# A change to a kernel

A Trainium2 kernel in Tile. Each change is traced through the code before it is run; then its result is given, and at the end why.

## The inputs

From the reference program:

~~~python
D_MODEL = 1024
BATCH = 1
SEQ = 512
DEPTH = 2
N_A_LAYERS = max(1, DEPTH // 2)
N_B_LAYERS = DEPTH - N_A_LAYERS
DIFF_HEADS = 8
DIFF_QK_DIM = 64
DIFF_V_DIM = 2 * DIFF_QK_DIM
T5_BUCKETS = 32
T5_MAX_DISTANCE = 128
MLA_HEADS = 16
MLA_QK_NOPE = 128
MLA_QK_ROPE = 64
MLA_V_DIM = 128
MLA_Q_LORA = 512
MLA_KV_LORA = 256
ROPE_BASE = 10000.0
D_FF = 2816
CONV_WIDTH = 3
PLE_DIM = 256
Q_BLOCK = 128
RMS_EPS = 1e-6
NEG_INF = -1e30
POS_OFFSET_MAX = 1024
DEPTH_2 = 1
HEAD_DIM = 64
NSA_HEADS = 8
NSA_KV_HEADS = 2
NSA_GROUP = NSA_HEADS // NSA_KV_HEADS
CMP_BLOCK = 32
CMP_STRIDE = 16
CMP_HIDDEN = 256
SLC_BLOCK = 64
N_SELECT = 16
WINDOW = 512
NSA_Q_BLOCK = 64
N_BRANCH = 3
CONV_CHANNELS = 256
CONV_WIDTH_2 = 31
GLA_HEADS = 4
GLA_KEY_DIM = 128
GLA_VALUE_DIM = 256
GLA_GATE_RANK = 16
GLA_TAU = 16.0
GLA_CHUNK = 64
REL_BUCKETS = 32
REL_MAX_DIST = 128
D_FF_2 = -(-8 * D_MODEL // (3 * 256)) * 256
EPS = 1e-6
NEG = -1e30
BIG = 1e30
D_IN = sum(IN_SPLITS)
def setup_inputs(seed=0):
    out = dict(first_inputs(seed))
    for name, value in second_inputs(seed + 1).items():
        if name != "x":
            out[name + "_2"] = value
    return out
def setup_inputs(seed=0):
    import zlib
    import numpy as np
    out = dict(_drawn_inputs(seed))
    spreads = {}
    factors = {'a_lam_k1': 8.0,
     'a_lam_q2': 8.0,
     'kv_norm': 4.376,
     'ckv_norm': 4.806,
     'k_nope_norm': 8.0,
     'k_pe_norm': 8.0,
     'b_cq_norm': 8.0,
     'b_q_nope_norm': 8.0,
     'b_q_pe_norm': 8.0,
     'ffn_conv_b': 3.396,
     'ple_norm': 5.78,
     'mix_norm_g_2': 2.68,
     'cmp_pos_k_2': 8.0,
     'cmp_w1_k_2': 3.303,
     'cmp_b1_k_2': 64.0,
     'cmp_w2_k_2': 3.269,
     'cmp_pos_v_2': 15.627,
     'cmp_b1_v_2': 64.0,
     'conv_b_2': 23.45,
     'conv_ln_g_2': 22.548,
     'conv_ln_b_2': 64.0,
     'gla_b_alpha_2': 8.0,
     'gla_norm_g_2': 7.083,
     'ple_norm_g_2': 200.0,
     'ffn_norm_g_2': 8.0,
     'p_2': 3.754,
     'ple_w_gate_2': 5.343,
     'ple_w_proj_2': 3.758}
    for name, (base, spread) in spreads.items():
        noise = np.random.default_rng([zlib.crc32(name.encode()), seed]).standard_normal(out[name].shape)
        drawn = base * np.exp(spread * noise) if base else spread * noise
        out[name] = jnp.asarray(drawn.astype(out[name].dtype))
    for name, factor in factors.items():
        out[name] = (out[name] * factor).astype(out[name].dtype)
    return out
~~~

## The kernel

This version passes the check below. Parts that the changes do not touch are left out, as marked.

~~~python
import heapq
import math
from contextlib import ExitStack, contextmanager
import numpy as np
import concourse.bass as bass
import concourse.tile as tile
from concourse import mybir
from concourse.masks import make_identity
from concourse._compat import with_exitstack
F32 = mybir.dt.float32
F32R = mybir.dt.float32r
I32 = mybir.dt.int32
# ... lines 13 to 62 left out
    def add(self, gen, rank=1):
        self.n += 1
        self.threads.append([rank, self.n, gen, None])
        self.threads.sort(key=lambda j: (j[0], j[1]))
# ... lines 67 to 75 left out
                if isinstance(w, float):
                    wake = min(wake, w)
            if nxt is None:
                assert wake < math.inf, "threads wait for each other"
                self.now = wake
                continue
            self.end = self.now
            try:
                nxt[3] = next(nxt[2])
            except StopIteration:
                self.threads.remove(nxt)
class Engine:
    def __init__(self, od, raw, fixed, word):
        self.od, self.raw, self.fixed, self.word, self.busy = od, raw, fixed, word, []
    def slot(self, start, cost):
        self.busy = [b for b in self.busy if b[1] > self.od.now]
        for i, (a, b) in enumerate(self.busy):
            if start + cost <= a:
                break
            start = max(start, b)
        self.busy.append((start, start + cost))
        self.busy.sort()
        return start + cost
    def __getattr__(self, name):
        fn, od = getattr(self.raw, name), self.od
        if "dma" in name:
            return fn
        def issue(*args, **kw):
            out = [kw["out"] if "out" in kw else args[0]] + ([kw["accum_out"]] if "accum_out" in kw else [])
            aps = [a for a in (*args, *kw.values()) if isinstance(a, bass.AP)]
            n = max(math.prod(a.shape[1:]) for a in aps)
            start = max([od.now] + [od.ready.get(a.tensor.name, 0.0) for a in aps[0 if "out" in kw else 1:]])
            end = self.slot(start, (self.fixed + self.word * n) * FAC) + LAT
            od.end = max(od.end, end)
            for a in out:
                od.ready[a.tensor.name] = end
            for a in aps:
                if a.tensor.name in od.bank:
                    od.bank[a.tensor.name] = end
            return fn(*args, **kw)
        return issue
class Issue:
    def __init__(self, od, nc):
        self.tensor, self.sync = nc.tensor, nc.sync
        self.vector = Engine(od, nc.vector, 70.0, 1.05)
        self.scalar = Engine(od, nc.scalar, 190.0, 0.75)
        self.gpsimd = Engine(od, nc.gpsimd, 350.0, 1.0)
class Slots:
    def __init__(self, n):
        self.n, self.used = n, 0
    def take(self, k=1):
        if self.used + k > self.n:
            yield lambda: self.used + k <= self.n
        self.used += k
    def give(self, k=1):
        self.used -= k
class Pool:
    def __init__(self, sq, raw, bufs, space):
        self.sq, self.raw, self.bufs, self.space, self.gate = sq, raw, bufs, space, len(sq.closed)
    def tile(self, *args, **kw):
        t = self.raw.tile(*args, **kw)
        self.sq.tiles[t.tensor.name] = self, kw["tag"], kw.get("bufs") or self.bufs
        return t
class Sequence:
    ENGINES = ("PE", "Activation", "DVE", "Pool", "SP")
    KINDS = {"Matmult", "Activation", "TensorScalarPtr", "TensorTensor", "ISA", "TensorReduce", "Reciprocal",
             "TensorCopy", "Memset", "BNStats", "BNStatsAggregate", "CopyPredicated", "TensorScalarAffineSelect"}
    TABLES = {"Exp": 1, "Silu": 2, "Sigmoid": 3, "Sin": 4, "Ln": 5}
    def __init__(self, tc):
        self.tc, self.tiles, self.closed, self.parts = tc, {}, [], None
    @contextmanager
    def pool(self, name, bufs=1, space=bass.MemoryType.SB, **k):
        with self.tc.tile_pool(name=name, bufs=bufs, space=space, **k) as raw:
            p = Pool(self, raw, bufs, space)
            yield p
        self.closed.append(p)
    def traced(self):
        return list(self.tc.nc.cur_bb.bb.instructions)
    @staticmethod
    def cost(i, engine, dma, ins, outs):
# ... lines 156 to 169 stand in the diff
            return took, took
        big = sum(words(a) > 1 and words(a) * 2 > n for a in ins)
        if i.opcode == "TensorScalarPtr":
            took = 215.0 + 1.04 * n if big > 1 else 150.0 + 0.65 * n
        else:
            took = 150.0 + 1.06 * n
        return took - 60.0, took
    @staticmethod
    def box(a, whole):
        row = a.ap[0][0]
        if whole or not row:
            return 0, 1 << 30, 0, 1 << 30
        p0, c0 = a.offset // row, a.offset % row
        return p0, p0 + a.ap[0][1], c0, c0 + 1 + sum(abs(st) * (n - 1) for st, n in a.ap[1:])
    def graph(self):
        ops, hist, users = [], {}, {}
        insts = self.traced()
        a, b = self.parts
        for at, i in enumerate(insts):
            engine = str(i.engine).split(".")[-1]
            dma = i.opcode == "DMACopy"
            if a <= at < b or not dma and (engine not in self.ENGINES or i.opcode not in self.KINDS):
                continue
            ins, outs = ([x.bass_ap for x in side if hasattr(x, "bass_ap")] for side in (i.ins, i.outs))
            k, preds, starts = len(ops), set(), set()
            for side, write in ((ins, False), (outs, True)):
                for x in side:
                    name = x.tensor.name
                    known = self.tiles.get(name)
                    if known is None and not write:
                        continue
                    if known is not None:
                        users.setdefault(name, []).append(k)
                        if known[0].space == bass.MemoryType.PSUM:
                            for e, j in hist.setdefault(name, {}).items():
                                if j != k:
                                    (starts if e == engine else preds).add(j)
                            hist[name][engine] = k
                            continue
                    p0, p1, c0, c1 = self.box(x, known is None or known[0].space != bass.MemoryType.SB)
                    keep = []
                    for e in hist.get(name, ()):
                        w, q0, q1, d0, d1, j = e
                        if j != k and q0 < p1 and p0 < q1 and d0 < c1 and c0 < d1:
                            if w or write:
                                preds.add(j)
                            if write and p0 <= q0 and q1 <= p1 and c0 <= d0 and d1 <= c1:
                                continue
                        keep.append(e)
                    keep.append((write, p0, p1, c0, c1, k))
                    hist[name] = keep
            table = self.TABLES.get(str(getattr(i, "func", "")).split(".")[-1], 0) if engine == "Activation" else 0
            ops.append((i, engine, dma, self.cost(i, engine, dma, ins, outs), preds, at < a, table, starts))
        self.share(ops, users)
        return ops
    def share(self, ops, users):
        places, gates = {}, {}
        for name in sorted(users, key=lambda n: users[n][0]):
            pool, tag, n = self.tiles[name]
# ... lines 229 to 236 stand in the diff
            else:
                at = min(range(n), key=lambda j: users[ring[j]][-1])
                assert users[ring[at]][-1] < first, (name, ring)
                before, ring[at] = users[ring[at]], name
            if pool.gate and pool.space == bass.MemoryType.SB:
                if id(pool) not in gates:
                    gates[id(pool)] = [users[m][-1] for m in users if self.tiles[m][0] in self.closed[:pool.gate]]
                before = before + [j for j in gates[id(pool)] if j < first]
            for k in set(users[name]):
                ops[k][4].update(j for j in before if j < k)
    def schedule(self, ops):
        nexts, left = [[] for _ in ops], [len(o[4]) + len(o[7]) for o in ops]
        for k, o in enumerate(ops):
            for j in o[4]:
                nexts[j].append((k, True))
            for j in o[7]:
                nexts[j].append((k, False))
        ready = [0.0] * len(ops)
        future = {e: [] for e in self.ENGINES}
        now = {e: [] for e in future}
        free = dict.fromkeys(future, 0.0)
        order = {e: [] for e in future}
        table, early = 0, sum(o[5] for o in ops)
        held = []
        def open_(k):
            if early and not ops[k][5]:
                held.append(k)
            else:
                heapq.heappush(future[ops[k][1]], (ready[k], k))
        for k in range(len(ops)):
            if not left[k]:
                open_(k)
        for _ in ops:
            best = None
            for e in future:
                while future[e] and future[e][0][0] <= free[e]:
                    heapq.heappush(now[e], heapq.heappop(future[e])[1])
                at = free[e] if now[e] else future[e][0][0] if future[e] else None
                if at is not None and (best is None or at < best[0]):
                    best = at, e
            at, e = best
            while future[e] and future[e][0][0] <= at:
                heapq.heappush(now[e], heapq.heappop(future[e])[1])
            k = heapq.heappop(now[e])
            _, _, _, (pitch, took), _, first, tab, _ = ops[k]
            if tab and tab != table:
                at, table = at + (1280.0 if table else 0.0), tab
            free[e] = at + pitch
            order[e].append(k)
            for j, whole in nexts[k]:
                ready[j] = max(ready[j], at + (took + (54.0 if ops[j][1] == "PE" else 35.0) if whole else 1.0))
                left[j] -= 1
                if not left[j]:
                    open_(j)
            if first:
                early -= 1
                if not early:
                    for j in held:
                        open_(j)
        return order, max(free.values())
    def run(self):
        ops = self.graph()
        order, _ = self.schedule(ops)
        for e in self.ENGINES:
            seq = [ops[k][0] for k in order[e] if not ops[k][5]]
            for x, y in zip(seq, seq[1:]):
                self.tc.add_manual_dep(y, x.name, mybir.DependencyInfo(
                    mybir.DependencyClass.NoSync, mybir.DependencyReason.DATA), reason="order")
class Normed:
    def __init__(self):
        self.flag = [Flag() for _ in range(NT)]
class Model:
    def __init__(self, ctx, tc, I, O):
        self.tc, self.I, self.O = tc, I, O
        self.n, self.rings = 0, {"acc": [], "tr": [], "s": []}
        self.od, self.g, self.sq = Order(), {}, Sequence(tc)
        nc = self.nc = Issue(self.od, tc.nc)
        self.acc, self.wu, self.xs, self.cr, self.sl = Slots(4), Slots(WB), Slots(2), Slots(3), Slots(2)
        pool = lambda name, **k: ctx.enter_context(self.sq.pool(name, **k))
        self.cp = pool("cp", bufs=1)
        self.hp = pool("hp", bufs=1)
        self.wp = pool("wp", bufs=4)
# ... lines 319 to 332 left out
    def phase(self, name, bufs=1, **k):
        return self.sq.pool(name, bufs=bufs, reuse_waits="tile", **k)
# ... lines 335 to 364 left out
    def after(self, fn, flag=None, rank=0):
        at = self.due()
# ... lines 367 to 431 left out
        at = 0
# ... lines 433 to 445 left out
        raw = self.wp.tile([P, 1024], F32, name=self.uid("wr"), tag="wr", bufs=RB)
# ... lines 447 to 462 left out
        parts, at = [], 0
# ... lines 464 to 473 left out
        ps, held = {}, []
# ... lines 475 to 494 left out
        held = [(u, *load(u)) for u in range(nu - tail, nu)]
# ... lines 496 to 505 left out
    def gemm_feat(self, x, units, w, tiles, evac, cut=1):
# ... lines 507 to 630 left out
        nc, I, tc = self.nc, self.I, self.tc
# ... lines 632 to 678 left out
    def columns(self, first):
        I, cp = self.I, self.cp
        chunks = lambda v: v.rearrange("(c p) -> c p", p=P)
        if first:
# ... lines 683 to 686 left out
        rows, at = [], 0
# ... lines 688 to 733 left out
    def layer_a(self, nxt):
        nc, I, od = self.nc, self.I, self.od
        W, Wo, ga = I["a_w_qkv"][0], I["a_w_o"][0], self.g["attn_norm", 0]
        quarter = lambda i: [(W, i * 256, 256), (W, 1024 + i * 256, 256)]
        first = [self.weight_cols(0, 2, quarter(0), ga)]
        self.load_x((1,))
        first.append(self.weight_cols(2, 2, quarter(0), ga))
# ... lines 741 to 745 left out
        with self.phase("la") as pp:
# ... lines 747 to 769 left out
            unit = lambda k0, m, pieces: first.pop(0) if first else self.weight_cols(k0, m, pieces, ga)
# ... lines 771 to 878 left out
        on = pp.tile([P, 4, P], F32, name=self.uid("on"), tag="qn", bufs=3)
        nc.scalar.activation(on.rearrange("p g d -> p (g d)"), o, AF.Square)
        ss = self.stat([P, 4], "ss4")
        nc.vector.tensor_reduce(ss, on, axis=AX.X, op=ALU.add)
# ... lines 883 to 1035 left out
        nc, I, cw = self.nc, self.I, self.cw[l]
# ... lines 1037 to 1052 left out
        nc, I = self.nc, self.I
# ... lines 1054 to 1061 left out
        nc, I = self.nc, self.I
# ... lines 1063 to 1100 left out
        nc, I, od = self.nc, self.I, self.od
# ... lines 1102 to 1286 left out
        at = (0, 1, 3, 6)
# ... lines 1288 to 1322 left out
    def mixer(self, x, nxt):
        nc, I, od = self.nc, self.I, self.od
# ... lines 1325 to 1327 left out
        with self.phase("mx") as pp:
# ... lines 1329 to 1383 left out
            with self.phase("mxc") as pc:
                X2 = [pc.tile([P, 2, S], F32, name=f"X2{i}", tag=f"X2{i}") for i in range(2)]
                cmp, first = [fl(), fl()], fl()
# ... lines 1387 to 1429 left out
                def begin():
                    yield from self.wait(*cmp, ready, fq[0])
                    first.done = True
# ... lines 1433 to 1435 left out
                od.run(first)
# ... lines 1437 to 1511 left out
        nc, I = self.nc, self.I
# ... lines 1513 to 1609 left out
        bank, at = None, S
# ... lines 1611 to 1647 left out
        nc, I = self.nc, self.I
# ... lines 1649 to 1817 left out
    at, g = {}, m.g
# ... lines 1819 to 1851 left out
    I = {n: nc.dram_tensor(n, a.shape, mybir.dt.from_np(a.dtype), kind="ExternalInput").ap()
         for n, a in arrays.items()}
# ... lines 1854 to 1858 left out
~~~

## The check

Each version is built for the chip and then run in the instruction-level simulator with its race detector on. The run must end, and the outputs must be finite and agree with the reference within bounds. A version can fail by a data race, a semaphore race, a deadlock, NaN or inf, wrong values, a read of memory that it has not written, or a refusal by the build. The simulator fills memory that was never written with NaN and refuses most reads of bytes that still belong to an earlier tile. Tile gives a tile its slot at its first write; tiles of one tag take their slots in the order in which the code first writes them, while other ready work may be reordered; a deadlock over slots is found when the kernel is built. The race detector takes semaphore waits and drains, with what follows from them, as order. Queue order serves between TensorE's matmuls and transposes, except in the row-tile case below; on another engine it does not order a compute instruction's write after an earlier compute instruction's read, whatever the distance. It also counts as data races, when nothing orders them, two engines on one PSUM bank and 32-partition quadrant, reads included; two matmuls from different row tiles of one tiling mode into one bank and quadrant; and two Pool instructions in which different Q7 cores both read or both write the same 16 partitions, the cores being counted from each operand's start partition. A wait on an engine's compute instruction covers its earlier compute instructions. Most reads of SBUF or PSUM bytes last written under another tensor's name are refused, padding included.

## Change 1, to the kernel above

~~~diff
--- before.py
+++ after.py
@@ -156,14 +156,16 @@
         words = lambda a: math.prod(n for _, n in a.ap[1:])
         n = max([words(a) for a in ins + outs] or [1])
         if dma:
-            return 410.0, 1900.0 + 4.0 * n * 128 / 140.0
+            return 410.0, 1700.0 + 2.1 * n
         if engine == "PE":
             n = words(ins[0])
             f32 = ins[0].dtype == F32 and not any(a.tensor.name.startswith("ident") for a in ins)
-            pitch = max(223.0, 1.67 * n) if f32 else max(109.0, n / 2.4 + 13.6)
-            return pitch, pitch + 165.0
+            if f32:
+                return max(223.0, n / 1.2 + 30.0), 175.0 + 1.66 * n
+            pitch = max(110.0, n / 2.4 + 13.6)
+            return pitch, pitch + 162.0
         if engine == "Activation":
-            took = 175.0 + 0.82 * n + (110.0 if len(ins) > 1 and n > 64 else 0.0)
+            took = 180.0 + 0.85 * n + (110.0 if len(ins) > 1 and n > 64 else 0.0)
             return (took + 150.0, took + 90.0) if len(outs) > 1 else (took - 20.0, took)
         if engine == "Pool":
             took = 400.0 + 155.0 * n if i.opcode == "TensorTensor" else 100.0 + 0.9 * n
@@ -229,8 +231,10 @@
             first = users[name][0]
             ring, latest = places.setdefault((id(pool), tag), ([], []))
             before = []
-            if latest and latest[0] != first:
-                ops[first][7].add(latest[0])
+            if latest:
+                for k in users[name]:
+                    if k != latest[0]:
+                        ops[k][7].add(latest[0])
             latest[:] = [first]
             if len(ring) < n:
                 ring.append(name)
~~~

### Trace

1. Hunks in order.
 - `cost`, DMA line: the completion estimate changes from `1900.0 + 4.0 * n * 128 / 140.0` to `1700.0 + 2.1 * n`; the pitch stays at 410.
 - `cost`, PE lines: the fp32 branch now returns its own pair, and the other branch gets new constants.
 - `cost`, Activation line: 175/0.82 becomes 180/0.85.
 - `share`: the start edge from the previous tile's first user, held in `ops[..][7]`, now goes to every user of the next tile of a tag rather than to its first user only.
 - No tile, tag, `bufs`, operand, shape, semaphore or PSUM bank is named in any hunk.

2. What can the returned numbers reach? `cost` is called in `graph`, in `ops.append((i, engine, dma, self.cost(i, engine, dma, ins, outs), ...))`, and is unpacked in `schedule` as `(pitch, took)`.
 - `pitch` feeds `free[e]` and `took` feeds `ready[j]`; both serve only to choose `order`.
 - `run` discards the second result (`order, _ = self.schedule(ops)`) and turns `order` into `add_manual_dep(..., NoSync, ...)` between neighbours on one engine.
 - The class `Engine`, with its `fixed`, `word` and `od.ready`, does not call `cost`. So the traced instructions and their operands are the same as before, and only the per-engine order can differ.

3. Are the new returns well formed? Numbers follow.
 - A DMA with n = 1024 gives (410, 3850.4); before it gave about 5645.
 - An fp32 matmul with n = 512 gives max(223, 456.7) = 456.7 and 175 + 849.9 = 1024.9. With n = 128 it gives max(223, 136.7) = 223 and 387.5.
 - A non-fp32 matmul with n = 512 gives 226.9 and 388.9.
 - Activation with n = 512, one input and one output gives took = 615.2 and returns (595.2, 615.2).
 - Each is a pair of finite positive floats. In the PE block both paths return, so nothing falls through to the `Pool` test with an unset name. `n` in the DMA line is set above by `n = max([...] or [1])`.

4. The loop in `share`: does `for k in users[name]` clobber something used later? The names live at that point include `name, pool, tag, n, first, ring, latest, before`. `k` is next bound by `for k in set(users[name])`. The comprehension and the lambda have their own scopes. Nothing is overwritten.

5. Can a new edge point backward or to itself, making a cycle that leaves `left[k]` above zero?
 - Names are taken in the order `sorted(users, key=lambda n: users[n][0])`, so within a tag the previous `first` is at most the present `first`.
 - `users[name]` is appended with `k = len(ops)` as the trace proceeds, so it is nondecreasing, and every k is at least `first`, hence at least `latest[0]`.
 - The equal case is removed by `if k != latest[0]`.
 - First tile of a tag: `latest` is empty and no edge is made. Second tile with users 10, 14, 30 after a first tile starting at 4: edges 4→10, 4→14, 4→30. A later tile starting at 50 after one starting at 41: 41→50 and on upward.
 - All edges rise in index. The preds in `ops[k][4]` also rise, through `j != k` on earlier history and `j < k`. The graph is acyclic.

6. Counting: an instruction can appear twice in `users[name]`, and a j can lie in both sets of one op. `ops[k][7]` is a set, so the repeat adds nothing. For a j in both sets, `left` is `len(o[4]) + len(o[7])`, and `nexts[j]` gets one entry for each, so two decrements meet two counts. `open_` fires once, when the count reaches zero.

7. The `early` gate: could an op with `at < a` now wait for one held back? Edges rise in index, and `first` is `at < a`, so every predecessor of an early op is early too. Held ops open when `early` reaches 0. Since the heap always has a ready op of a DAG, `best` is never None in `at, e = best`.

8. Can the new order deadlock over slots, given that Tile grants a slot at first write and keeps a tag's first writes in code order?
 - Take a tag with n = 2 and tiles T0, T1, T2. `ring` holds T0 and T1; T2 replaces the one with the smaller last user, say T0, after the assert `users[ring[at]][-1] < first`. Then `ops[k][4].update(j for j in before if j < k)` puts every user of T0 before every user of T2.
 - In the scheduled sequence, then, when T2 is first touched, one slot has no user outstanding.
 - First-touch order: formerly only T2's first traced user was tied to T1's first user. If T2 is an SBUF tile with two writes on separate boxes, say users 20 and 22, `graph` gives no pred between them, so 22 could be put ahead of T1's first user. Now 22 also carries the edge, so every access of T2 follows T1's first.
 - The previous tile's own later user may precede its own first, but both still follow the tile before it. The order of first writes by tag can therefore be met.
 - A whole sequence exists in which each grant is possible and each engine's neighbours keep their order. Grants within a tag wait for earlier releases and for the tag's order of first writes, so likely another interleaving of the engines does not turn that into a cycle. This suspicion closes on the `ops[k][7].add(latest[0])` loop together with the `before` line.

9. Does a reordering expose a data race? The added deps are NoSync and only order issue, so the semaphores remain Tile's to derive from the accesses.
 - SBUF overlaps: `preds.add(j)` keeps write/read and write/write pairs in traced order.
 - PSUM: `(starts if e == engine else preds).add(j)` keeps every access to one PSUM tile in traced order on one engine and across engines, so accumulation groups keep their first matmul first. The Trainium skill's PSUM page has the first matmul clear the bits of its bank and quadrants; two live PSUM tiles do not share a bank, so interleaving groups of different tiles does not clear another group's bits.
 - Reuse of a bank by a later tile waits on the `before` users in the order, and on the release in Tile.

10. Space and values: no `bufs` or shape changes, so no space sum is affected. The Activation tables are handled per order (`if tab and tab != table` is only a time charge), so no value depends on the estimates.

11. The instructions in `a <= at < b` are skipped by `graph`, and the code that sets `parts` is left out. The skipping itself is not altered, so nothing printed ties it to the new edges.

12. Weighing: the cost constants only alter a preference among valid orders, and the `share` edges tighten that set while staying acyclic. The riskiest point is the later write of a multi-write tile taken ahead of an earlier tile of its tag, and the new loop over `users[name]` closes it. A small remainder stays with a new order meeting a dependency that `graph` does not model, which would show as a deadlock at the build. The forecast is a pass.

Verdict before the run: it passes the check (chance of passing: 90 in 100).

### Result

The version passed the check.

## Why change 1 passed

A near version deadlocked:

~~~text
DeadlockException: Deadlock detected!
Tile wr2636_16113 (needed by I-16116, InstDMACopy from kernel.py::452) is waiting for a slot of tag 'wr' of pool 'wp' (bufs=2); all of that tag's slots are held by wr2625_16034, wr2633_16101.
If the tiles on a line above must be live at the same time, raise bufs= for their tag or give some of them another tag.
  line 1857, in kernel: with tile.TileContext(nc, schedule_with_timeline_sim=True) as tc:
~~~

From that version to this one:

~~~diff
--- before.py
+++ after.py
@@ -232,6 +232,8 @@
             ring, latest = places.setdefault((id(pool), tag), ([], []))
             before = []
-            if latest and latest[0] != first:
-                ops[first][7].add(latest[0])
+            if latest:
+                for k in users[name]:
+                    if k != latest[0]:
+                        ops[k][7].add(latest[0])
             latest[:] = [first]
             if len(ring) < n:
~~~

The rule that decides the case is Tile's slot rule. A tile takes its slot at its first write, so the order that `run` pins on the engines must let the tiles of a tag start in turn.

The weakest place is a tile with several users. For an SBUF tile, `graph` adds no dependency between two writes whose boxes do not overlap. The old line `ops[first][7].add(latest[0])` tied only the first traced user, so a later user could be sorted ahead of the previous tile's first one.

`for k in users[name]:` with `ops[k][7].add(latest[0])` now puts every user behind that first one. The `before` edges keep it behind the users of the tile whose slot it replaces. Both kinds of edge rise in index, so they make no cycle.

The near version has the same cost constants and differs only in these lines. Its message shows `wr2636_16113`, needed by the `InstDMACopy` I-16116, waiting while `wr2625_16034` and `wr2633_16101` hold both slots of tag `wr`. Likely a non-first user of some tile was ordered too early, and the release of the held `wr` tiles came to depend on it. The message does not name that user, and the load code is left out.

On a chip. No chip run of this version is shown, and a pass in the simulator leaves that open.

The trace in hindsight. Step 8 decided it: it found the second write "ahead of T1's first user" and closed it with the line that separates the two versions.

Step 12 is false where it says "the cost constants only alter a preference among valid orders", a set that the new edges are said only to tighten. With the old edge not every order was valid: the near version has the same constants with the old edge, and its chosen order deadlocked at the build.

Step 8's "another interleaving of the engines does not turn that into a cycle" was argued without a printed line, and step 11 rested on left-out code. The pass settles the build-time deadlock left as a remainder in step 12, for this order only. Step 3's numbers recount correctly.

To carry over. When a change retunes the costs of a scheduler that pins engine order, check that every user of a tile, not only its first traced one, is held behind the first user of the previous tile of its tag.
